# Tail of the down projection: residual rows prefetched into a larger buffer, output tiles finished in place, half-row mean squares reworked

A Trainium2 kernel in raw Bass, reviewed for correctness before it was run.

## The reference

~~~python
import jax, jax.numpy as jnp
from jax import lax
import numpy as np
D_MODEL = 1024
BATCH = 1
SEQ = 1024
DEPTH = 1
MIX_WIDTH = D_MODEL
POOL_WINDOWS = (2, 4, 8, 16)
N_POOL_GROUPS = 4
POOL_WIDTH = D_MODEL // 4
POOL_GROUP = POOL_WIDTH // N_POOL_GROUPS
CONV_WIDTH = D_MODEL // 4
CONV_HEADS = 4
CONV_K = 3
HEAD_DIM = 64
N_Q_HEADS = (D_MODEL // 2) // HEAD_DIM
N_KV_HEADS = 2
GQA_GROUP = N_Q_HEADS // N_KV_HEADS
Q_WIDTH = N_Q_HEADS * HEAD_DIM
KV_WIDTH = N_KV_HEADS * HEAD_DIM
WINDOW = 128
BLOCK = 128
IN_SIZES = (POOL_WIDTH, CONV_WIDTH, CONV_WIDTH, CONV_WIDTH, Q_WIDTH, KV_WIDTH, KV_WIDTH)
IN_WIDTH = POOL_WIDTH + 3 * CONV_WIDTH + Q_WIDTH + 2 * KV_WIDTH
D_FF = 2816
EPS = 1e-6
NEG_INF = -1e30
kernel_name = "hybrid_pool_conv_swa_sink_block"
def rms_norm(x, g):
    xf = x.astype(jnp.float32)
    y = xf * lax.rsqrt(jnp.mean(xf * xf, axis=-1, keepdims=True) + EPS)
    return (y * g.astype(jnp.float32)).astype(x.dtype)
def causal_dwconv(u, w):
    k = w.shape[0]
    s = u.shape[1]
    up = jnp.pad(u, ((0, 0), (k - 1, 0), (0, 0)))
    y = up[:, 0:s, :] * w[0]
    for j in range(1, k):
        y = y + up[:, j:j + s, :] * w[j]
    return y
def pool_mixer(u, w_grp, scale):
    bn, s, _ = u.shape
    uf = u.astype(jnp.float32)
    cs = jnp.pad(jnp.cumsum(uf, axis=1), ((0, 0), (1, 0), (0, 0)))
    cnt_base = jnp.arange(1, s + 1, dtype=jnp.int32)
    outs = []
    for g, w in enumerate(POOL_WINDOWS):
        c = cs[:, :, g * POOL_GROUP:(g + 1) * POOL_GROUP]
        lagged = jnp.pad(c, ((0, 0), (w - 1, 0), (0, 0)))[:, :s, :]
        cnt = jnp.minimum(cnt_base, w).astype(jnp.float32)
        mean = (c[:, 1:, :] - lagged) / cnt[None, :, None]
        outs.append(mean - uf[:, :, g * POOL_GROUP:(g + 1) * POOL_GROUP])
    d = jnp.stack(outs, axis=2)
    y = jnp.einsum('bsgc,gcd->bsgd', d, w_grp.astype(jnp.float32)).reshape(bn, s, POOL_WIDTH)
    return (y * scale.astype(jnp.float32)).astype(u.dtype)
def swa_sink_attention(q, k, v, sinks):
    bn, s, _ = q.shape
    nb = s // BLOCK
    qb = q.reshape(bn, nb, BLOCK, N_KV_HEADS, GQA_GROUP, HEAD_DIM)
    kb = k.reshape(bn, nb, BLOCK, N_KV_HEADS, HEAD_DIM)
    vb = v.reshape(bn, nb, BLOCK, N_KV_HEADS, HEAD_DIM)
    pad = ((0, 0), (1, 0), (0, 0), (0, 0), (0, 0))
    kk = jnp.concatenate([jnp.pad(kb, pad)[:, :nb], kb], axis=2)
    vv = jnp.concatenate([jnp.pad(vb, pad)[:, :nb], vb], axis=2)
    scores = jnp.einsum('bnqhgd,bnkhd->bnhgqk', qb, kk,
                        preferred_element_type=jnp.float32) * (HEAD_DIM ** -0.5)
    blk = jnp.arange(nb, dtype=jnp.int32)[:, None, None] * BLOCK
    qpos = blk + jnp.arange(BLOCK, dtype=jnp.int32)[None, :, None]
    kpos = blk - BLOCK + jnp.arange(2 * BLOCK, dtype=jnp.int32)[None, None, :]
    diff = qpos - kpos
    mask = (diff >= 0) & (diff < WINDOW) & (kpos >= 0)
    scores = jnp.where(mask[None, :, None, None, :, :], scores, NEG_INF)
    sink = jnp.broadcast_to(
        sinks.astype(jnp.float32).reshape(1, 1, N_KV_HEADS, GQA_GROUP, 1, 1),
        scores.shape[:-1] + (1,))
    probs = jax.nn.softmax(jnp.concatenate([scores, sink], axis=-1), axis=-1)[..., :2 * BLOCK]
    out = jnp.einsum('bnhgqk,bnkhd->bnqhgd', probs.astype(vv.dtype), vv)
    return out.reshape(bn, s, Q_WIDTH)
def setup_inputs(seed: int = 0) -> dict:
    key = jax.random.key(seed)
    ks = jax.random.split(key, 16)
    f32 = jnp.float32
    def nrm(k, shape, scale):
        return jax.random.normal(k, shape, f32) * scale
    def gain(k, width):
        return 1.0 + 0.1 * jax.random.normal(k, (DEPTH, width), f32)
    return {
        "x": nrm(ks[0], (BATCH, SEQ, D_MODEL), 1.0),
        "norm_mix_pre": gain(ks[1], D_MODEL),
        "w_in": nrm(ks[2], (DEPTH, D_MODEL, IN_WIDTH), D_MODEL ** -0.5),
        "pool_w": nrm(ks[3], (DEPTH, N_POOL_GROUPS, POOL_GROUP, POOL_GROUP), POOL_GROUP ** -0.5),
        "pool_scale": gain(ks[4], POOL_WIDTH),
        "conv_w": nrm(ks[5], (DEPTH, CONV_K, CONV_WIDTH), CONV_K ** -0.5),
        "attn_sinks": nrm(ks[6], (DEPTH, N_Q_HEADS), 0.5),
        "w_o": nrm(ks[7], (DEPTH, MIX_WIDTH, D_MODEL), MIX_WIDTH ** -0.5),
        "norm_mix_post": gain(ks[8], D_MODEL),
        "norm_ffn_pre": gain(ks[9], D_MODEL),
        "ffn_w_up": nrm(ks[10], (DEPTH, D_MODEL, 2 * D_FF), D_MODEL ** -0.5),
        "ffn_conv_w": nrm(ks[11], (DEPTH, CONV_K, 2 * D_FF), CONV_K ** -0.5),
        "ffn_conv_b": nrm(ks[12], (DEPTH, 2 * D_FF), 0.02),
        "ffn_w_down": nrm(ks[13], (DEPTH, D_FF, D_MODEL), D_FF ** -0.5),
        "norm_ffn_post": gain(ks[14], D_MODEL),
    }
def reference(x, norm_mix_pre, w_in, pool_w, pool_scale, conv_w, attn_sinks, w_o,
              norm_mix_post, norm_ffn_pre, ffn_w_up, ffn_conv_w, ffn_conv_b, ffn_w_down,
              norm_ffn_post):
    offsets = []
    acc = 0
    for sz in IN_SIZES[:-1]:
        acc += sz
        offsets.append(acc)
    for l in range(DEPTH):
        h = rms_norm(x, norm_mix_pre[l])
        proj = jnp.einsum('bsd,de->bse', h, w_in[l])
        u_pool, g_b, g_c, u_conv, q, k, v = jnp.split(proj, offsets, axis=-1)
        y_pool = pool_mixer(u_pool, pool_w[l], pool_scale[l])
        y_conv = g_b * causal_dwconv(g_c * u_conv, conv_w[l])
        y_attn = swa_sink_attention(q, k, v, attn_sinks[l])
        mix = jnp.einsum('bse,ed->bsd', jnp.concatenate([y_pool, y_conv, y_attn], axis=-1), w_o[l])
        x = x + rms_norm(mix, norm_mix_post[l])
        h = rms_norm(x, norm_ffn_pre[l])
        up = causal_dwconv(jnp.einsum('bsd,df->bsf', h, ffn_w_up[l]), ffn_conv_w[l]) + ffn_conv_b[l]
        gate, val = jnp.split(up, 2, axis=-1)
        ff = jnp.einsum('bsf,fd->bsd', jax.nn.silu(gate) * val, ffn_w_down[l])
        x = x + rms_norm(ff, norm_ffn_post[l])
    return x
_drawn_inputs = setup_inputs
def setup_inputs(seed=0):
    import zlib
    import numpy as np
    out = dict(_drawn_inputs(seed))
    spreads = {}
    factors = {'attn_sinks': 8.0, 'ffn_conv_b': 3.532}
    for name, (base, spread) in spreads.items():
        noise = np.random.default_rng([zlib.crc32(name.encode()), seed]).standard_normal(out[name].shape)
        drawn = base * np.exp(spread * noise) if base else spread * noise
        out[name] = __import__('jax').numpy.asarray(drawn.astype(out[name].dtype))
    for name, factor in factors.items():
        out[name] = (out[name] * factor).astype(out[name].dtype)
    return out
~~~

## The kernel before

This version passed the check below.

Parts that the change does not touch are left out, as marked.

~~~python
from contextlib import ExitStack
import concourse.bass as bass
import numpy as np
from concourse import mybir
F32 = mybir.dt.float32
F32R = mybir.dt.float32r
U32 = mybir.dt.uint32
ALU = mybir.AluOpType
ACT = mybir.ActivationFunctionType
AX = mybir.AxisListType
P = 128
SEQ = 1024
DM = 1024
KD = DM // P
NT = SEQ // P
HALF = 512
IN_W = 1792
NIN = IN_W // P
DFF = 2816
NF = DFF // P
HD = 64
NH = 8
EPS = 1e-6
QK_SCALE = HD ** -0.5
NEG = -1e30
PAD = 16
POOL_WINDOWS = (2, 4, 8, 16)
RAW = 4
SPLIT = 2
# ... lines 30 to 32 left out
IN_ORDER = (12, 13, 8, 9, 10, 11, 0, 1, 4, 6, 2, 5, 7, 3)
UNIT = [(b, kv) for kv in range(2) for b in range(3)]
UNIT += [(b, kv) for b in range(3, NT) for kv in range(2)]
UNITS = len(UNIT)
SLOT0 = 5
SLOTS = 2 * (NIN - SLOT0)
POOL_SLOT = (8, 10)
PLAIN = 3
SEVEN = NF - PLAIN
HK = NF // 2
DOWN_PRODUCTS = ((1, 0, True), (2, 0, False), (7, 4, True), (5, 0, True), (6, 0, False),
                 (3, 0, False), (4, 4, False))
STEPS = 7 * HK
NEGATED = 4
DOWN_RING = 6
LEAD = 2
TAIL = 4
RING = 6
ENTRY_LAST = (4, 5, 6, 7)
def build(nc, consts, x, norm_mix_pre, w_in, pool_w, pool_scale, conv_w, attn_sinks, w_o,
          norm_mix_post, norm_ffn_pre, ffn_w_up, ffn_conv_w, ffn_conv_b, ffn_w_down,
          norm_ffn_post, out):
    x2_dram = nc.dram_tensor("x2_dram", (SEQ, DM), F32, kind="Internal").ap()
    act_dram = nc.dram_tensor("act_dram", (DFF, SEQ), F32, kind="Internal").ap()
    r_dram = {i: nc.dram_tensor(f"r{i}_dram", (HK * P, HALF), F32, kind="Internal").ap()
              for i in (4, 5, 6, 7)}
    s_dram = {i: nc.dram_tensor(f"s{i}_dram", (HK * P, HALF), F32, kind="Internal").ap()
# ... lines 60 to 66 left out
    NC = consts.shape[1]
    ctx = ExitStack()
    with ctx:
        def alloc(stack, name, shape, dt=F32):
            return stack.enter_context(nc.sbuf_tensor(name, shape, dt))
        def sem(name):
            return ctx.enter_context(nc.semaphore(name))
# ... lines 74 to 77 left out
        neg_sinks = alloc(ctx, "neg_sinks", [P, NH])
        sumsq = alloc(ctx, "sumsq", [P, 32])
        meansq = alloc(ctx, "meansq", [P, 32])
        rstd = alloc(ctx, "rstd", [P, 32])
        half_sums = alloc(ctx, "half_sums", [P, 8])
        power = alloc(ctx, "power", [P, 1])
        neg_bias = alloc(ctx, "neg_bias", [P, NF])
        small = alloc(ctx, "small", [P, 2, 6, 4])
        wraw = alloc(ctx, "wraw", [P, RAW, DM])
        whi = alloc(ctx, "whi", [P, SPLIT, DM], F32R)
        wlo = alloc(ctx, "wlo", [P, SPLIT, DM], F32R)
        gain_a = alloc(ctx, "gain_a", [P, DM])
        h1 = ExitStack()
        k_hi = alloc(h1, "k_hi", [P, 2, SEQ], F32R)
# ... lines 92 to 94 left out
        h1.close()
        h1b = ExitStack()
        alloc(h1b, "under_mix_att", [P, NT * KD * P])
        mix_att = alloc(h1b, "mix_att", [P, NT, 2, 4, P])
        h1b.close()
        h2 = ExitStack()
        h2hi = alloc(h2, "h2hi", [P, NT, KD, P], F32R)
        h2lo = alloc(h2, "h2lo", [P, NT, KD, P], F32R)
        h2.close()
        h3 = ExitStack()
        ffa = alloc(h3, "ffa", [P, 4, DM])
        ffb = alloc(h3, "ffb", [P, 4, DM])
        ob = alloc(h3, "ob", [P, 4, DM])
        x2f = alloc(h3, "x2f", [P, 4, DM])
        h3.close()
        alloc(ctx, "region_h", [P, 2 * NT * KD * P])
        x1 = ExitStack()
        hhi = alloc(x1, "hhi", [P, NT, KD, P], F32R)
        hlo = alloc(x1, "hlo", [P, NT, KD, P], F32R)
        wo_hi = hhi[:].rearrange("p t k c -> p t (k c)")
        wo_lo = hlo[:].rearrange("p t k c -> p t (k c)")
        xa = ExitStack()
        xin = alloc(xa, "xin", [P, 3, DM])
        hrow_a = alloc(xa, "hrow_a", [P, 2, DM])
        xa.close()
        xb_ = ExitStack()
# ... lines 121 to 138 left out
        xc = ExitStack()
        gain_b = alloc(xc, "gain_b", [P, DM])
        mhi = alloc(xc, "mhi", [P, 2, KD, P], F32R)
        mlo = alloc(xc, "mlo", [P, 2, KD, P], F32R)
        xres = alloc(xc, "xres", [P, DM])
        x2b = alloc(xc, "x2b", [P, 2, DM])
        hrow_c = alloc(xc, "hrow_c", [P, DM])
        xc.close()
        x1.close()
        x2_ = ExitStack()
        r_hi = [alloc(x2_, f"r_hi{i}", [P, 4, 4, P], F32R) for i in range(4)]
        r_lo = [alloc(x2_, f"r_lo{i}", [P, 4, 4, P], F32R) for i in range(4)]
        w2hi = alloc(x2_, "w2hi", [P, 2, DM], F32R)
        w2lo = alloc(x2_, "w2lo", [P, 2, DM], F32R)
        w_sums = alloc(x2_, "w_sums", [P, 4, HALF])
        yg = alloc(x2_, "yg", [P, 2, SEQ])
        yv = alloc(x2_, "yv", [P, 2, SEQ])
        x2_.close()
        x2a = ExitStack()
        alloc(x2a, "under_r_made", [P, 4 * 4 * HALF])
        r_full = [alloc(x2a, f"r_full{i}", [P, 4, HALF]) for i in range(4)]
        x2a.close()
        x3_ = ExitStack()
        dhi = alloc(x3_, "dhi", [P, 2, DM], F32R)
        dlo = alloc(x3_, "dlo", [P, 2, DM], F32R)
        x3_.close()
        act_sum = cst[:, 0:HALF]
        v_chan = pool_d[:, 1, :]
        ps = ctx.enter_context(nc.psum_tensor("ps", [P, 8, HALF], F32))
        def banks(b, n=2):
            return ps[:, b:b + n, :].rearrange("p b c -> p (b c)")
        ident = cst[:, 0:P]
        free_gt = cst[:, P:2 * P]
        cur_ok = cst[:, 2 * P:3 * P]
        prev_ok = cst[:, 3 * P:4 * P]
        inv_cnt = cst[:, 4 * P:4 * P + 2 * PAD].rearrange("p (i c) -> p i c", i=2)
        inv_w = cst[:, 4 * P + 2 * PAD:4 * P + 2 * PAD + 2]
        def pool_sc(i):
# ... lines 177 to 189 left out
        gain_out_in = sem("gain_out_in")
        xin_in = [sem(f"xin_in{i}") for i in range(3)]
        xres_in = sem("xres_in")
        landed = [sem(f"w_landed{i}") for i in range(RAW)]
        x2_saved = [sem("x2_saved0"), sem("x2_saved1")]
        act_saved = [sem("act_saved0"), sem("act_saved1")]
        act_added = [sem("act_added0"), sem("act_added1")]
        sum_saved = sem("act_sums_saved")
        sum_added = sem("act_sums_added")
        w_copied = sem("down_weight_blocks_copied")
        w_summed = sem("down_weight_blocks_added")
        down_landed = [sem(f"down_landed{i}") for i in range(RAW)]
        x2_in = [sem(f"x2_in{i}") for i in range(4)]
        out_saved = [sem(f"out_saved{i}") for i in range(4)]
        w_rounded = sem("w_rounded")
        w_split = sem("w_split")
        set_ = sem("small_consts_set")
        par_turned = sem("params_transposed")
        par_ok = sem("params_ready")
        squared = sem("squares_summed")
        halves_added = sem("half_sums_added")
        ms_ready = sem("meansq_ready")
        rstd_ready = sem("rstd_ready")
        hrow_ready = sem("hrow_ready")
        turned = sem("hrow_transposed")
        ht_rounded = sem("ht_rounded")
        ht_split = sem("ht_split")
        proj_done = sem("proj_done")
        k_rounded = sem("k_rounded")
        q_rounded = sem("q_rounded")
        k_ready = sem("k_ready")
        q_ready = sem("q_ready")
        v_ready = sem("v_chan_ready")
# ... lines 223 to 280 left out
        ALL_PROJECTED = NIN + 2
# ... lines 282 to 323 left out
        def _(sp):
# ... lines 325 to 342 left out
            def load_step(s):
                i, k = divmod(s, HK)
                if s < RAW:
                    sp.wait_ge(u_split, 4 * (SEVEN - 2 + s // 2) + 4)
                else:
                    sp.wait_ge(d_split, s - RAW + 1)
# ... lines 349 to 381 left out
                      .then_inc(landed[n % RAW], 16)
            def save_act(p):
                sp.wait_ge(act_ready, p + 1)
                rows, j = slice(p * P, (p + 1) * P), p % 2
                if p < HK:
                    sp.dma_start(act_dram[rows, 0:HALF], yv[:, j, 0:HALF]).then_inc(act_saved[j], 16)
                    sp.dma_start(r_dram[7][rows, :], yv[:, j, HALF:]).then_inc(act_saved[j], 16)
                    sp.wait_ge(sum_ready, p + 1)
                    for i in (5, 6, 4):
                        sp.dma_start(r_dram[i][rows, :], act_sum).then_inc(sum_saved, 16)
                else:
                    sp.dma_start(act_dram[rows, :], yv[:, j, :]).then_inc(act_saved[j], 16)
            def load_x(t):
                if t >= 3:
                    sp.wait_ge(hrow_ready, t - 2)
                sp.dma_start(xin[:, t % 3, :], x_d[t * P:(t + 1) * P, :])\
                  .then_inc(xin_in[t % 3], 16)
            load_x(0)
            load_x(1)
            sp.dma_start(gain_a[:, :], norm_mix_pre.broadcast_to([P, DM])).then_inc(gain_in, 16)
            sp.dma_start(cst[:, :], consts).then_inc(consts_in, 16)
            load_in(0)
            load_in(1)
            load_x(2)
            for t in range(3, NT):
# ... lines 407 to 431 left out
            sp.wait_ge(pool_out, 2)
            sp.dma_start(gain_b[:, :], norm_ffn_pre.broadcast_to([P, DM]))\
              .then_inc(gains_mix_in, 16)
            sp.dma_start(xres[:, :], x_d[0:P, :]).then_inc(xres_in, 16)
            for n in range(UP0, UP0 + RAW):
                load_up(n, n % RAW, (n - UP0) // 2, (n - UP0) % 2)
            for t in range(NT):
                sp.wait_ge(x2_ready, t + 1)
                sp.dma_start(x2_dram[t * P:(t + 1) * P, :], x2b[:, t % 2, :])\
                  .then_inc(x2_saved[t % 2], 16)
                if t < NT - 1:
                    sp.dma_start(xres[:, :], x_d[(t + 1) * P:(t + 2) * P, :])\
                      .then_inc(xres_in, 16)
            sp.wait_ge(hrow_ready, 2 * NT)
            sp.dma_start(gain_a[:, :], norm_ffn_post.broadcast_to([P, DM]))\
              .then_inc(gain_out_in, 16)
            for p in range(2, NF):
                load_pair(p)
                if p >= 3:
                    save_act(p - 3)
            for s in range(RAW):
                load_step(s)
            save_act(NF - 3)
            save_act(NF - 2)
            for s in range(RAW, 2 * RAW):
                load_step(s)
            save_act(NF - 1)
            for s in range(2 * RAW, STEPS):
                load_step(s)
                if s == 3 * HK:
                    sp.wait_ge(bank_done, 4)
                    for q in x2_saved:
                        sp.wait_ge(q, 16 * NT // 2)
                    for t in range(4):
                        sp.dma_start(x2f[:, t, :], x2_dram[(4 + t) * P:(5 + t) * P, :])\
                          .then_inc(x2_in[t], 16)
            for t in range(4):
                sp.wait_ge(final, t + 1)
                sp.dma_start(out_d[(4 + t) * P:(5 + t) * P, :], ob[:, t, :]).then_inc(out_saved[t], 16)
                sp.dma_start(x2f[:, t, :], x2_dram[t * P:(t + 1) * P, :]).then_inc(x2_in[t], 16)
            for t in range(4):
                for c in range(2):
                    cols = slice(c * HALF, (c + 1) * HALF)
                    sp.wait_ge(final, 4 + 2 * t + c + 1)
                    sp.dma_start(out_d[t * P:(t + 1) * P, cols], ob[:, t, cols])\
                      .then_inc(out_saved[t], 16)
            for q in out_saved:
                sp.wait_ge(q, 48)
        @block.gpsimd
        def _(pool):
            pool.memset(power[:, :], -0.5).then_inc(set_, 1)
            pool.memset(neg_big[:, :], NEG).then_inc(set_, 1)
            pool.memset(pool_mat[:, :, :], 0.0).then_inc(set_, 1)
            def root(i, seen):
                pool.wait_ge(squared, seen)
                pool.tensor_scalar(meansq[:, i:i + 1], sumsq[:, i:i + 1], 1.0 / DM, EPS,
                                   ALU.mult, ALU.add).then_inc(ms_ready, 1)
                pool.wait_ge(ms_ready, seen)
                pool.tensor_tensor(rstd[:, i:i + 1], meansq[:, i:i + 1], power[:, :], ALU.pow)\
                    .then_inc(rstd_ready, 1)
            for i in range(NT):
# ... lines 493 to 503 left out
            pool.wait_ge(w_copied, 16 * 4)
            pool.dma_start(s_dram[1][:, :], w_down_blocks[1, 1], accum_op=ALU.add)\
                .then_inc(w_summed, 16)
            pool.dma_start(s_dram[3][:, :], w_down_blocks[1, 0], accum_op=ALU.add)\
# ... lines 508 to 513 left out
            def whole_quarter(i, out):
                hi, lo = (block_of(h, i).rearrange("p t k c -> p t (k c)") for h in (h2hi, h2lo))
                pool.tensor_tensor(r_full[out][:, :, :], hi, lo, ALU.add).then_inc(quartered, 1)
            def sum_weights(q):
                pair = PLAIN + q
# ... lines 519 to 530 left out
                pool.wait_ge(summed, 3 * q + 2)
                pool.tensor_tensor(w_sums[:, 3, :], w_sums[:, 2, :], raw[:, 1, :], ALU.add)\
                    .then_inc(summed, 1)
            pool.wait_ge(ht_split, 2 * NT)
# ... lines 535 to 537 left out
            pool.wait_ge(w_summed, 48)
            pool.dma_start(s_dram[4][:, :], s_dram[2][:, :], accum_op=ALU.add,
                           max_dma_last_dim=4 * HALF).then_inc(w_summed, 16)
            def add_act(p):
# ... lines 542 to 546 left out
                for i in (7, 6):
                    pool.dma_start(r_dram[i][rows, :], yv[:, j, HALF:], accum_op=ALU.add)\
                        .then_inc(act_added[j], 16)
                pool.wait_ge(sum_ready, p + 1)
                pool.dma_start(r_dram[4][rows, :], act_sum, accum_op=ALU.add).then_inc(sum_added, 16)
            for q in range(SEVEN):
                sum_weights(q)
                if PLAIN + q - 2 >= HK:
                    add_act(PLAIN + q - 2)
            add_act(NF - 2)
            add_act(NF - 1)
            for t in range(4):
                root(3 * NT + t, 3 * NT + 1 + t)
            for t in range(4):
                i = 3 * NT + 4 + t
                pool.wait_ge(squared, 3 * NT + 8 + t + 1)
                pool.tensor_tensor(sumsq[:, i:i + 1], half_sums[:, 2 * t:2 * t + 1],
                                   half_sums[:, 2 * t + 1:2 * t + 2], ALU.add)\
                    .then_inc(halves_added, 1)
                pool.wait_ge(halves_added, t + 1)
                pool.tensor_scalar(meansq[:, i:i + 1], sumsq[:, i:i + 1], 1.0 / DM, EPS,
                                   ALU.mult, ALU.add).then_inc(ms_ready, 1)
                pool.wait_ge(ms_ready, i + 1)
                pool.tensor_tensor(rstd[:, i:i + 1], meansq[:, i:i + 1], power[:, :], ALU.pow)\
                    .then_inc(rstd_ready, 1)
        @block.scalar
        def _(act):
            def round_weight(base, q, hi, slot):
                n = base + RAW * q
                act.wait_ge(landed[base % RAW], 16 * (base // RAW + 1 + q))
                act.activation(hi[:, slot, :], wraw[:, base % RAW, :], ACT.Copy)\
                   .then_inc(w_rounded, 1)
            def round_ring(n):
                r = n if n < W_O0 else n - KD
# ... lines 581 to 583 left out
            def square_x(t):
                act.wait_ge(xin_in[t % 3], 16 * (t // 3 + 1))
                if t >= 2:
                    act.wait_ge(turned, t - 1)
                act.activation(hrow_a[:, t % 2, :], xin[:, t % 3, :], ACT.Square,
                               accum_out=sumsq[:, t:t + 1]).then_inc(squared, 1)
            def round_h(i, hi):
                act.wait_ge(turned, i + 1)
# ... lines 592 to 644 left out
            def copy_attended(u):
                act.wait_ge(pv_done, u + 1)
                b, kv = UNIT[u]
                act.activation(mix_att[:, b, kv, 0:2, :].rearrange("p k c -> p (k c)"),
                               ps[:, 7, 0:2 * P], ACT.Copy).then_inc(pv_out, 1)
            def copy_pooled(i):
                act.wait_ge(pool_mixed, i + 1)
                act.activation(mix_pc[:, :, i, :], banks(4).rearrange("p (t c) -> p t c", t=NT),
                               ACT.Copy, scale=pool_sc(i)).then_inc(pool_out, 1)
            def evacuate(s):
                if s < 0:
# ... lines 656 to 668 left out
            def start_conv(c):
                act.wait_ge(conv_v, c + 1)
                act.activation(gate_y[:, :], conv_in[:, :], ACT.Copy,
                               scale=conv_tap(2, c)).then_inc(conv_y, 1)
            act.wait_ge(par_ok, 3)
            for u in range(UNITS):
# ... lines 675 to 717 left out
            for t in range(NT):
# ... lines 719 to 722 left out
                act.activation(x2b[:, t % 2, :], banks(src), ACT.Square,
                               accum_out=sumsq[:, NT + 2 * t:NT + 2 * t + 1]).then_inc(squared, 1)
                if t + 2 < NT:
                    round_mix(t + 2)
# ... lines 727 to 729 left out
                act.activation(hrow_c[:, :], x2b[:, t % 2, :], ACT.Square,
                               accum_out=sumsq[:, NT + 2 * t + 1:NT + 2 * t + 2])\
                   .then_inc(squared, 1)
                if t in (4, 5):
                    round_ring(UP0 + t - 4)
            round_h(2 * NT - 1, h2hi)
            def plain_step(p):
# ... lines 737 to 742 left out
                act.activation(yg[:, j, :], banks(4 * j), ACT.Identity, bias=ffn_bias(p),
                               scale=ffn_tap(2, p)).then_inc(yg_started, 1)
                act.wait_ge(up_done, 2 * p + 2)
                if p + 1 < PLAIN:
# ... lines 747 to 754 left out
            def start_silu(p):
                act.wait_ge(up_freed, 2 * p + 1)
                act.activation(yg[:, p % 2, :], yg[:, p % 2, :], ACT.Silu).then_inc(silu_done, 1)
            def round_difference(i):
                act.wait_ge(r_made, i + 1)
# ... lines 760 to 762 left out
            def round_entry(q, i):
                pair = PLAIN + q
                before = 4 * q + i - RING
                if before >= 0:
                    act.wait_ge(seven_done, 7 * (before // 4) + ENTRY_LAST[before % 4])
                elif (4 * q + i) % RING >= 2:
                    act.wait_ge(up_done, 2 * PLAIN)
# ... lines 770 to 780 left out
            def keep(q, which):
                pair = PLAIN + q
                g0, g1, v0, v1 = pair_banks(pair)
                act.wait_ge(seven_done, 7 * q + which + 1)
                if which == 0:
                    act.wait_ge(act_ready, pair - 1)
# ... lines 787 to 789 left out
                out = (yg[:, pair % 2, 0:HALF], yg[:, pair % 2, HALF:], yv[:, pair % 2, 0:HALF])[which]
                act.activation(out, ps[:, (v0, g1, v0)[which], :], ACT.Copy).then_inc(kept, 1)
            def start_gate(q):
                pair = PLAIN + q
                act.wait_ge(seven_done, 7 * q + 6)
                act.wait_ge(folded, 3 * q + 3)
                act.activation(yg[:, pair % 2, :], banks(4 * (pair % 2)), ACT.Identity,
                               bias=ffn_bias(pair), scale=ffn_tap(2, pair)).then_inc(yg_started, 1)
            def start_value(q):
                pair = PLAIN + q
                act.wait_ge(seven_done, 7 * q + 7)
                act.wait_ge(folded, 3 * q + 3)
                act.activation(yv[:, pair % 2, :], banks(4 * (pair % 2) + 2), ACT.Identity,
                               bias=neg_bias[:, pair:pair + 1], scale=ffn_tap(2, pair + NF))\
                   .then_inc(yv_started, 1)
            def round_step(s):
                i = s // HK
                before = s - DOWN_RING
                if s < 2:
                    act.wait_ge(seven_done, 7 * (SEVEN - 2) + 6 + s)
                elif s < 4:
                    act.wait_ge(seven_done, 7 * (SEVEN - 1) + 2 + s)
                elif s < DOWN_RING:
                    act.wait_ge(seven_done, 7 * SEVEN)
                elif before % HK >= HK - LEAD:
                    act.wait_ge(bank_done, 4 * (before // HK + 1))
                else:
                    act.wait_ge(step_done, (HK - LEAD) * (before // HK) + before % HK + 1)
                act.wait_ge(down_landed[step_raw(s)], 32 * (s // RAW + 1))
                hi, raw = step_place(s, False), wraw[:, step_raw(s), :]
                if i == NEGATED:
                    act.activation(hi[:, 0:HALF], raw[:, 0:HALF], ACT.Copy, scale=-1.0)
                    act.activation(hi[:, HALF:], raw[:, HALF:], ACT.Copy).then_inc(d_rounded, 1)
                else:
                    act.activation(hi, raw, ACT.Copy).then_inc(d_rounded, 1)
            def copy_product(i, t):
                out = {0: ffb[:, t, 0:HALF], 1: ffa[:, t, 0:HALF], 3: ffa[:, t, HALF:]}[i]
                act.wait_ge(bank_done, 4 * i + t + 1)
                act.activation(out, ps[:, t, :], ACT.Copy).then_inc(part_copied, 1)
            def square(src, total, seen):
                if seen > 0:
                    act.wait_ge(squared, 3 * NT + seen)
                act.activation(src[1], src[0], ACT.Square, accum_out=total).then_inc(squared, 1)
            for q in x2_saved:
                act.wait_ge(q, 16 * NT // 2)
            act.wait_ge(neg_ready, 1)
            plain_step(0)
            plain_step(1)
            round_difference(0)
            round_entry(0, 0)
            round_entry(0, 1)
            round_difference(1)
            plain_step(2)
            round_difference(2)
            round_entry(0, 2)
            round_entry(0, 3)
            round_difference(3)
            for q in range(SEVEN):
                if q >= 1:
                    start_value(q - 1)
                    start_silu(PLAIN + q - 1)
                if q + 1 < SEVEN:
                    round_entry(q + 1, 0)
                for which in range(3):
                    keep(q, which)
                if q + 1 < SEVEN:
                    for i in range(1, 4):
                        round_entry(q + 1, i)
# ... lines 858 to 860 left out
                start_gate(q)
            start_value(SEVEN - 1)
            start_silu(NF - 1)
            for s in range(4, STEPS):
                i, k = divmod(s, HK)
                if k == LEAD and i - 1 in (0, 1, 3):
                    for t in range(4):
                        copy_product(i - 1, t)
                if i == 6 and LEAD <= k < LEAD + 4:
                    t = k - LEAD
                    act.wait_ge(part_added, 12 + t + 1)
                    square((ffb[:, t, :], yg[:, 0, :]), sumsq[:, 3 * NT + t:3 * NT + t + 1], t)
                round_step(s)
            for t in range(4):
                square((ffa[:, t, 0:HALF], yg[:, 0, 0:HALF]), half_sums[:, 2 * t:2 * t + 1], 4 + t)
            for t in range(4):
                act.wait_ge(bank_done, 24 + t + 1)
                square((ps[:, 4 + t, :], yg[:, 0, 0:HALF]), half_sums[:, 2 * t + 1:2 * t + 2], 8 + t)
        @block.vector
        def _(dve):
            steps = [0]
            def finish_step(instruction):
                instruction.then_inc(dve_step, 1)
                steps[0] = steps[0] + 1
                dve.wait_ge(dve_step, steps[0])
            def low_weight(base, q, hi, lo, slot):
                n = base + RAW * q
                dve.wait_ge(w_rounded, n + 1)
                dve.tensor_tensor(lo[:, slot, :], wraw[:, base % RAW, :], hi[:, slot, :],
                                  ALU.subtract).then_inc(w_split, 1)
# ... lines 891 to 893 left out
            def norm_x(t):
# ... lines 895 to 897 left out
                dve.scalar_tensor_tensor(hrow_a[:, t % 2, :], xin[:, t % 3, :], rstd[:, t:t + 1],
                                         gain_a[:, :], ALU.mult, ALU.mult)\
                   .then_inc(hrow_ready, 1)
            def low_h(i, hi, lo):
# ... lines 902 to 935 left out
            dve.wait_ge(par_turned, 1)
            dve.tensor_copy(par_a[:, :], ps[:, 6, 0:4 * NF + 8]).then_inc(par_ok, 1)
            dve.tensor_copy(par_b[:, :], ps[:, 7, 0:4 * NF]).then_inc(par_ok, 1)
            dve.wait_ge(par_ok, 3)
            dve.tensor_scalar(neg_bias[:, :], par_b[:, 3 * NF:4 * NF], -1.0, None, ALU.mult)\
# ... lines 941 to 987 left out
            def mask_probs(u):
# ... lines 989 to 996 left out
                last.then_inc(p_masked, 1)
            def trailing_sum(dst, src, by, rows=slice(0, P)):
                finish_step(dve.tensor_tensor(dst[rows, PAD:], src[rows, PAD:],
                                            src[rows, PAD - by:PAD + SEQ - by], ALU.add))
# ... lines 1001 to 1024 left out
            def conv_step(s):
# ... lines 1026 to 1030 left out
                if s == 4:
                    gate_conv(0, take(7 + s), slice(0, NT))
            def gate_conv(c, src, tiles):
                as_tiles = "p (t c) -> p t c"
                dve.tensor_tensor(mix_pc[:, tiles, 2 + c, :],
# ... lines 1036 to 1100 left out
            for t in range(NT):
# ... lines 1102 to 1104 left out
                dve.scalar_tensor_tensor(rows, banks(wo_bank(t)), rstd[:, i:i + 1], gain_a[:, :],
                                         ALU.mult, ALU.mult).then_inc(wo_norm, 1)
                dve.wait_ge(wo_norm, t + 1)
                dve.wait_ge(xres_in, 16 * (t + 1))
                dve.tensor_tensor(rows, rows, xres[:, :], ALU.add).then_inc(x2_ready, 1)
                if t + 2 < NT:
                    low_mix(t + 2)
# ... lines 1112 to 1114 left out
                dve.scalar_tensor_tensor(hrow_c[:, :], rows, rstd[:, i + 1:i + 2], gain_b[:, :],
                                         ALU.mult, ALU.mult).then_inc(hrow_ready, 1)
                if t in (4, 5):
                    low_ring(UP0 + t - 4)
            low_h(2 * NT - 1, h2hi, h2lo)
            def add_taps(y, src, f):
                finish_step(dve.scalar_tensor_tensor(y[:, 1:], src[:, :SEQ - 1], ffn_tap(1, f),
                                                   y[:, 1:], ALU.mult, ALU.add))
                dve.scalar_tensor_tensor(y[:, 2:], src[:, :SEQ - 2], ffn_tap(0, f), y[:, 2:],
                                         ALU.mult, ALU.add).then_inc(up_freed, 1)
            def low_step(s):
                dve.wait_ge(d_rounded, s + 1)
# ... lines 1127 to 1140 left out
            def gate_value(p, sign):
# ... lines 1142 to 1145 left out
                if p < HK:
                    dve.scalar_tensor_tensor(y[:, near], y[:, near], sign, g[:, near],
                                             ALU.mult, ALU.mult)
                    dve.scalar_tensor_tensor(y[:, far], y[:, far], -sign, g[:, far],
                                             ALU.mult, ALU.mult).then_inc(act_ready, 1)
                else:
                    dve.scalar_tensor_tensor(y, y, sign, g, ALU.mult, ALU.mult)\
# ... lines 1153 to 1156 left out
                dve.tensor_tensor(act_sum, y[:, far], y[:, near],
                                  ALU.add if p < HK else ALU.subtract).then_inc(sum_ready, 1)
            def plain_step(p):
                if p + 1 < PLAIN:
# ... lines 1161 to 1173 left out
            def low_entry(q, i):
# ... lines 1175 to 1181 left out
                else:
                    dve.wait_ge(summed, 3 * q + 3)
                    src = w_sums[:, 2 * i - 2:2 * i, :]
                dve.tensor_tensor(lo, src, hi, ALU.subtract).then_inc(u_split, 1)
            def fold(q, which):
                pair = PLAIN + q
                g0, g1, v0, v1 = pair_banks(pair)
                dve.wait_ge(seven_done, 7 * q + 4 + which)
                dve.wait_ge(kept, 3 * q + 1 + which)
                part = (yg[:, pair % 2, 0:HALF], yg[:, pair % 2, HALF:], yv[:, pair % 2, 0:HALF])[which]
                dve.tensor_tensor(ps[:, (g0, v1, g1)[which], :], ps[:, (g0, v0, g1)[which], :], part,
                                  ALU.add).then_inc(folded, 1)
            plain_step(0)
            dve.wait_ge(quartered, 2)
# ... lines 1196 to 1237 left out
            def add_product(i, t):
                left, right = ffb[:, t, 0:HALF], ffb[:, t, HALF:]
                dve.wait_ge(bank_done, 4 * i + t + 1)
                if i == 2:
                    dve.wait_ge(part_copied, t + 1)
                    dve.tensor_tensor(right, ps[:, 4 + t, :], left, ALU.add).then_inc(part_added, 1)
                elif i == 4:
                    dve.wait_ge(part_added, 4 + 2 * t)
                    dve.scalar_tensor_tensor(right, ps[:, t, :], -1.0, right, ALU.mult, ALU.subtract)\
                       .then_inc(part_added, 1)
                    dve.wait_ge(part_added, 4 + 2 * t + 1)
                    dve.wait_ge(part_copied, 8 + t + 1)
                    dve.scalar_tensor_tensor(ps[:, 4 + t, :], right, -1.0, ffa[:, t, HALF:],
                                             ALU.mult, ALU.subtract).then_inc(part_added, 1)
                else:
                    dve.tensor_tensor(left, ps[:, t, :], left, ALU.add).then_inc(part_added, 1)
            def finish_tile(t):
                dve.wait_ge(rstd_ready, 3 * NT + t + 1)
                finish_step(dve.scalar_tensor_tensor(ob[:, t, :], ffb[:, t, :],
                                                   rstd[:, 3 * NT + t:3 * NT + t + 1],
                                                   gain_a[:, :], ALU.mult, ALU.mult))
                dve.wait_ge(x2_in[t], 16)
                dve.tensor_tensor(ob[:, t, :], ob[:, t, :], x2f[:, t, :], ALU.add).then_inc(final, 1)
            dve.wait_ge(gain_out_in, 16)
            for s in range(4, STEPS):
                i, k = divmod(s, HK)
                if k == LEAD and i - 1 in (2, 4, 5):
                    for t in range(4):
                        add_product(i - 1, t)
                low_step(s)
                if i == 6 and LEAD + 2 <= k < LEAD + 6:
                    finish_tile(k - LEAD - 2)
            for t in range(4):
                dve.wait_ge(out_saved[t], 16)
                dve.tensor_tensor(ob[:, t, 0:HALF], ffa[:, t, 0:HALF], gain_a[:, 0:HALF], ALU.mult)
            for t in range(4):
                i = 3 * NT + 4 + t
                dve.wait_ge(squared, 3 * NT + 8 + t + 1)
                finish_step(dve.scalar_tensor_tensor(ob[:, t, HALF:], ps[:, 4 + t, :], -1.0,
                                                   gain_a[:, HALF:], ALU.mult, ALU.mult))
                dve.wait_ge(rstd_ready, i + 1)
                dve.wait_ge(x2_in[t], 32)
                for c in range(2):
                    cols = slice(c * HALF, (c + 1) * HALF)
                    dve.scalar_tensor_tensor(ob[:, t, cols], ob[:, t, cols],
                                             rstd[:, i:i + 1], x2f[:, t, cols],
                                             ALU.mult, ALU.add).then_inc(final, 1)
        @block.tensor
        def _(pe):
            def product(acc, w_hi, w_lo, x_hi, x_lo, first, last, looped=False):
                pe.matmul(acc, w_hi, x_hi, start=first, stop=False, skip_group_check=looped)
                pe.matmul(acc, w_hi, x_lo, start=False, stop=False, skip_group_check=looped)
                return pe.matmul(acc, w_lo, x_hi, start=False, stop=last,
                                 skip_group_check=looped)
            def turn(i, rows):
                pe.wait_ge(hrow_ready, i + 1)
                b, _ = turn_banks(i)
                for k in range(KD):
                    last = pe.transpose(ps[:, b + k // 4, (k % 4) * P:(k % 4 + 1) * P],
                                        rows[:, k * P:(k + 1) * P], ident)
                last.then_inc(turned, 1)
# ... lines 1299 to 1302 left out
            def channels(acc_bank, slot, hi, lo, tiles, ks=range(KD)):
                acc = ps[:, acc_bank, :].rearrange("p (t c) -> p t c", t=4)
                acc = acc[:, tiles.start % 4:(tiles.stop - 1) % 4 + 1, :]
                for k in ks:
# ... lines 1307 to 1483 left out
            def seventh(q, s, i, half, hi, lo, bank, fresh):
# ... lines 1485 to 1487 left out
                for k in range(4):
                    w = slice(k * P, (k + 1) * P)
                    last = product(acc, w_hi[:, half, w], w_lo[:, half, w], hi[:, :, k, :],
                                   lo[:, :, k, :], fresh and k == 0, k == 3, True)
                last.then_inc(seven_done, 1)
            for q in range(SEVEN):
                pair = PLAIN + q
# ... lines 1495 to 1523 left out
            for i, (_, bank, fresh) in enumerate(DOWN_PRODUCTS):
# ... lines 1525 to 1527 left out
                for ks in groups:
                    for t in range(4):
# ... lines 1530 to 1539 left out
                        if ks[-1] == HK - 1:
                            last.then_inc(bank_done, 1)
                    if ks[-1] < HK - 1:
                        last.then_inc(step_done, len(ks))
_INS = ["x", "norm_mix_pre", "w_in", "pool_w", "pool_scale", "conv_w", "attn_sinks", "w_o",
# ... lines 1545 to 1557 left out
def kernel(**inputs):
# ... lines 1559 to 1563 left out
    args = [nc.dram_tensor(name, a.shape, F32, kind="ExternalInput").ap()
            for name, a in arrays.items()]
    out = nc.dram_tensor("out_0", (1, SEQ, DM), F32, kind="ExternalOutput").ap()
# ... lines 1567 to 1570 left out
~~~

## The change

The change shortens the end of the kernel. `ob` is dropped and the output rows are finished in place in `ffb` and `ffa`. `x2f` grows to all eight row tiles, in space freed by the up-projection quarters, and its loads are spread over the down-projection steps so that none remains at the end. For the last four tiles the scalar engine scales its squares by `DM ** -0.5` and EPS is added early to the first half's mean, so GpSimd needs one add and one power per tile. Meanwhile the vector engine applies the gain to the PSUM half as soon as its bank is complete.

~~~diff
--- before.py
+++ after.py
@@ -103,10 +103,8 @@
         h2.close()
         h3 = ExitStack()
         ffa = alloc(h3, "ffa", [P, 4, DM])
         ffb = alloc(h3, "ffb", [P, 4, DM])
-        ob = alloc(h3, "ob", [P, 4, DM])
-        x2f = alloc(h3, "x2f", [P, 4, DM])
         h3.close()
         alloc(ctx, "region_h", [P, 2 * NT * KD * P])
         x1 = ExitStack()
         hhi = alloc(x1, "hhi", [P, NT, KD, P], F32R)
@@ -160,8 +158,9 @@
         x2a.close()
         x3_ = ExitStack()
         dhi = alloc(x3_, "dhi", [P, 2, DM], F32R)
         dlo = alloc(x3_, "dlo", [P, 2, DM], F32R)
+        x2f = alloc(x3_, "x2f", [P, NT, DM])
         x3_.close()
         act_sum = cst[:, 0:HALF]
         v_chan = pool_d[:, 1, :]
         ps = ctx.enter_context(nc.psum_tensor("ps", [P, 8, HALF], F32))
@@ -198,17 +197,17 @@
         sum_added = sem("act_sums_added")
         w_copied = sem("down_weight_blocks_copied")
         w_summed = sem("down_weight_blocks_added")
         down_landed = [sem(f"down_landed{i}") for i in range(RAW)]
-        x2_in = [sem(f"x2_in{i}") for i in range(4)]
+        x2_in = [sem(f"x2_in{i}") for i in range(NT)]
         out_saved = [sem(f"out_saved{i}") for i in range(4)]
         w_rounded = sem("w_rounded")
         w_split = sem("w_split")
         set_ = sem("small_consts_set")
         par_turned = sem("params_transposed")
         par_ok = sem("params_ready")
         squared = sem("squares_summed")
-        halves_added = sem("half_sums_added")
+        halves_ready = sem("half_means_ready")
         ms_ready = sem("meansq_ready")
         rstd_ready = sem("rstd_ready")
         hrow_ready = sem("hrow_ready")
         turned = sem("hrow_transposed")
@@ -390,8 +389,11 @@
                     for i in (5, 6, 4):
                         sp.dma_start(r_dram[i][rows, :], act_sum).then_inc(sum_saved, 16)
                 else:
                     sp.dma_start(act_dram[rows, :], yv[:, j, :]).then_inc(act_saved[j], 16)
+            def load_x2(i):
+                t = (i + 4) % NT
+                sp.dma_start(x2f[:, t, :], x2_dram[t * P:(t + 1) * P, :]).then_inc(x2_in[t], 16)
             def load_x(t):
                 if t >= 3:
                     sp.wait_ge(hrow_ready, t - 2)
                 sp.dma_start(xin[:, t % 3, :], x_d[t * P:(t + 1) * P, :])\
@@ -457,24 +459,22 @@
                 load_step(s)
             save_act(NF - 1)
             for s in range(2 * RAW, STEPS):
                 load_step(s)
-                if s == 3 * HK:
-                    sp.wait_ge(bank_done, 4)
+                if s == 2 * HK:
+                    sp.wait_ge(seven_done, 7 * SEVEN)
                     for q in x2_saved:
                         sp.wait_ge(q, 16 * NT // 2)
-                    for t in range(4):
-                        sp.dma_start(x2f[:, t, :], x2_dram[(4 + t) * P:(5 + t) * P, :])\
-                          .then_inc(x2_in[t], 16)
+                if s >= 2 * HK and s % 4 == 0 and (s - 2 * HK) // 4 < NT:
+                    load_x2((s - 2 * HK) // 4)
             for t in range(4):
                 sp.wait_ge(final, t + 1)
-                sp.dma_start(out_d[(4 + t) * P:(5 + t) * P, :], ob[:, t, :]).then_inc(out_saved[t], 16)
-                sp.dma_start(x2f[:, t, :], x2_dram[t * P:(t + 1) * P, :]).then_inc(x2_in[t], 16)
+                sp.dma_start(out_d[(4 + t) * P:(5 + t) * P, :], ffb[:, t, :]).then_inc(out_saved[t], 16)
             for t in range(4):
                 for c in range(2):
                     cols = slice(c * HALF, (c + 1) * HALF)
                     sp.wait_ge(final, 4 + 2 * t + c + 1)
-                    sp.dma_start(out_d[t * P:(t + 1) * P, cols], ob[:, t, cols])\
+                    sp.dma_start(out_d[t * P:(t + 1) * P, cols], ffa[:, t, cols])\
                       .then_inc(out_saved[t], 16)
             for q in out_saved:
                 sp.wait_ge(q, 48)
         @block.gpsimd
@@ -556,17 +556,14 @@
             add_act(NF - 2)
             add_act(NF - 1)
             for t in range(4):
                 root(3 * NT + t, 3 * NT + 1 + t)
+            pool.wait_ge(halves_ready, 1)
             for t in range(4):
                 i = 3 * NT + 4 + t
                 pool.wait_ge(squared, 3 * NT + 8 + t + 1)
-                pool.tensor_tensor(sumsq[:, i:i + 1], half_sums[:, 2 * t:2 * t + 1],
-                                   half_sums[:, 2 * t + 1:2 * t + 2], ALU.add)\
-                    .then_inc(halves_added, 1)
-                pool.wait_ge(halves_added, t + 1)
-                pool.tensor_scalar(meansq[:, i:i + 1], sumsq[:, i:i + 1], 1.0 / DM, EPS,
-                                   ALU.mult, ALU.add).then_inc(ms_ready, 1)
+                pool.tensor_tensor(meansq[:, i:i + 1], half_sums[:, 4 + t:4 + t + 1],
+                                   half_sums[:, t:t + 1], ALU.add).then_inc(ms_ready, 1)
                 pool.wait_ge(ms_ready, i + 1)
                 pool.tensor_tensor(rstd[:, i:i + 1], meansq[:, i:i + 1], power[:, :], ALU.pow)\
                     .then_inc(rstd_ready, 1)
         @block.scalar
@@ -825,12 +822,13 @@
             def copy_product(i, t):
                 out = {0: ffb[:, t, 0:HALF], 1: ffa[:, t, 0:HALF], 3: ffa[:, t, HALF:]}[i]
                 act.wait_ge(bank_done, 4 * i + t + 1)
                 act.activation(out, ps[:, t, :], ACT.Copy).then_inc(part_copied, 1)
-            def square(src, total, seen):
+            def square(src, total, seen, scale=1.0):
                 if seen > 0:
                     act.wait_ge(squared, 3 * NT + seen)
-                act.activation(src[1], src[0], ACT.Square, accum_out=total).then_inc(squared, 1)
+                act.activation(src[1], src[0], ACT.Square, scale=scale, accum_out=total)\
+                   .then_inc(squared, 1)
             for q in x2_saved:
                 act.wait_ge(q, 16 * NT // 2)
             act.wait_ge(neg_ready, 1)
             plain_step(0)
@@ -871,12 +869,14 @@
                     act.wait_ge(part_added, 12 + t + 1)
                     square((ffb[:, t, :], yg[:, 0, :]), sumsq[:, 3 * NT + t:3 * NT + t + 1], t)
                 round_step(s)
             for t in range(4):
-                square((ffa[:, t, 0:HALF], yg[:, 0, 0:HALF]), half_sums[:, 2 * t:2 * t + 1], 4 + t)
+                square((ffa[:, t, 0:HALF], yg[:, 0, 0:HALF]), half_sums[:, t:t + 1], 4 + t,
+                       DM ** -0.5)
             for t in range(4):
                 act.wait_ge(bank_done, 24 + t + 1)
-                square((ps[:, 4 + t, :], yg[:, 0, 0:HALF]), half_sums[:, 2 * t + 1:2 * t + 2], 8 + t)
+                square((ps[:, 4 + t, :], yg[:, 0, 0:HALF]), half_sums[:, 4 + t:4 + t + 1], 8 + t,
+                       DM ** -0.5)
         @block.vector
         def _(dve):
             steps = [0]
             def finish_step(instruction):
@@ -1252,13 +1252,14 @@
                 else:
                     dve.tensor_tensor(left, ps[:, t, :], left, ALU.add).then_inc(part_added, 1)
             def finish_tile(t):
                 dve.wait_ge(rstd_ready, 3 * NT + t + 1)
-                finish_step(dve.scalar_tensor_tensor(ob[:, t, :], ffb[:, t, :],
+                finish_step(dve.scalar_tensor_tensor(ffb[:, t, :], ffb[:, t, :],
                                                    rstd[:, 3 * NT + t:3 * NT + t + 1],
                                                    gain_a[:, :], ALU.mult, ALU.mult))
-                dve.wait_ge(x2_in[t], 16)
-                dve.tensor_tensor(ob[:, t, :], ob[:, t, :], x2f[:, t, :], ALU.add).then_inc(final, 1)
+                dve.wait_ge(x2_in[4 + t], 16)
+                dve.tensor_tensor(ffb[:, t, :], ffb[:, t, :], x2f[:, 4 + t, :], ALU.add)\
+                   .then_inc(final, 1)
             dve.wait_ge(gain_out_in, 16)
             for s in range(4, STEPS):
                 i, k = divmod(s, HK)
                 if k == LEAD and i - 1 in (2, 4, 5):
@@ -1266,21 +1267,22 @@
                         add_product(i - 1, t)
                 low_step(s)
                 if i == 6 and LEAD + 2 <= k < LEAD + 6:
                     finish_tile(k - LEAD - 2)
+            dve.wait_ge(squared, 3 * NT + 8)
             for t in range(4):
-                dve.wait_ge(out_saved[t], 16)
-                dve.tensor_tensor(ob[:, t, 0:HALF], ffa[:, t, 0:HALF], gain_a[:, 0:HALF], ALU.mult)
+                dve.tensor_tensor(ffa[:, t, 0:HALF], ffa[:, t, 0:HALF], gain_a[:, 0:HALF], ALU.mult)
+            dve.tensor_scalar(half_sums[:, 0:4], half_sums[:, 0:4], EPS, None, ALU.add)               .then_inc(halves_ready, 1)
             for t in range(4):
                 i = 3 * NT + 4 + t
-                dve.wait_ge(squared, 3 * NT + 8 + t + 1)
-                finish_step(dve.scalar_tensor_tensor(ob[:, t, HALF:], ps[:, 4 + t, :], -1.0,
-                                                   gain_a[:, HALF:], ALU.mult, ALU.mult))
+                dve.wait_ge(bank_done, 24 + t + 1)
+                dve.scalar_tensor_tensor(ffa[:, t, HALF:], ps[:, 4 + t, :], -1.0,
+                                         gain_a[:, HALF:], ALU.mult, ALU.mult)
                 dve.wait_ge(rstd_ready, i + 1)
-                dve.wait_ge(x2_in[t], 32)
+                dve.wait_ge(x2_in[t], 16)
                 for c in range(2):
                     cols = slice(c * HALF, (c + 1) * HALF)
-                    dve.scalar_tensor_tensor(ob[:, t, cols], ob[:, t, cols],
+                    dve.scalar_tensor_tensor(ffa[:, t, cols], ffa[:, t, cols],
                                              rstd[:, i:i + 1], x2f[:, t, cols],
                                              ALU.mult, ALU.add).then_inc(final, 1)
         @block.tensor
         def _(pe):
~~~

## The check

The check is the build for the chip, then a run in the instruction-level simulator with its race detector on. The run must end, and the outputs must be finite and agree with the reference within bounds. The ways it can end:

A. it passes
B. a data race: two accesses to the same memory (SBUF, PSUM or DRAM) that nothing orders, a PSUM bank conflict among them
C. a semaphore race: a wait that different increments can meet, or an increment or clear that is not ordered with a wait and can change what the wait sees
D. deadlock or hang: instructions wait on each other for ever, whether the build finds the cycle, the simulator stops, or the run times out
E. NaN or inf turns up in an output or on the way
F. wrong values: finite, but they differ from the reference by more than the check allows
G. a read of memory that was never written or still holds another tile's data, or an access out of bounds
H. the build refuses the kernel: no space, an operand or instruction that the hardware rules do not allow, or a check of the builder such as low-precision accumulation
I. the chip stops the program with an error

## The review, before the run

**Placement of `x2f`.** In `x3_`, `dhi` and `dlo` take 16 KiB and `x2f` takes 32 KiB, so it covers bytes 16 to 48 KiB. That is `r_hi2`, `r_hi3`, `r_lo0` and `r_lo1`. `w2hi` starts at 64 KiB and `yg` at 88 KiB, so both are clear of it. The last readers of the covered area are the seventh products, and `sp.wait_ge(seven_done, 7 * SEVEN)` precedes every load. Total space does not grow. Safe.

**Load schedule.** HK is 11, so the guard runs at s = 22. Loads fall at s = 24, 28, …, 52 with index 0 to 7, giving tiles 4, 5, 6, 7, 0, 1, 2, 3. Each `x2_in` receives 16 once and is waited at 16. `x2_saved` is waited before the first load. At s = 22 `load_step` has already needed `d_split` of 19, so the guard cannot block. Safe.

**`ffb` in place.** The ACT square reads `ffb[:, t, :]`. Then `squared`, GpSimd's root and `rstd_ready` lead to `finish_tile`, so the overwrite follows the read. `finish_step` separates the multiply from the add, and the store waits on `final`. Safe.

**`ffa` left half.** `dve.wait_ge(squared, 3 * NT + 8)` puts the in-place gain after the four squares. The count is 24 + 4 + 4 = 32, which is right. The later read is ordered through `halves_ready`, GpSimd and `rstd_ready`. Safe.

**Means.** Square with scale `DM ** -0.5` sums to x²/DM. EPS enters once, in columns 0 to 3, and columns 4 to 7 stay separate. `ms_ready` and `rstd_ready` still gain one per tile and reach i + 1. `out_saved` still reaches 48 and `final` reaches 12. No wait cycle appears: ACT's squares need nothing from the new DVE tail. Numerics look right.

**Last loop, PSUM.** ACT waits `bank_done, 24 + t + 1` and squares `ps[:, 4 + t, :]`. DVE now also waits only `bank_done, 24 + t + 1` and reads the same bank on all partitions. The old `dve.wait_ge(squared, 3 * NT + 8 + t + 1)` kept DVE behind ACT. That multiply has no data need of `squared`, so the wait appears to have been there for bank order. The Trainium skill's PSUM page counts two engines reading one bank and quadrant at once as a collision, with wrong data. Nothing now orders the two reads.

**Last loop, `ffa` right half.** This is the place that deserves the least trust. The multiply writes `ffa[:, t, HALF:]` and has lost both its `finish_step` and any increment. Two instructions later, column half c = 1 reads those bytes on the same engine.

The waits between are `rstd_ready, i + 1` and `x2_in[t], 16`. The first descends from `halves_ready`, which DVE raised before this multiply, and from ACT's squares. The second comes from DMAs issued at s = 40 to 52. Neither proves that the multiply has completed. The c = 0 instruction stands between, but it is not a wait.

The Trainium skill's VectorE page says the drain does not make a same-engine read after write safe, though it found one intervening operation enough on silicon. Elsewhere this kernel orders such pairs explicitly. `add_product` waits on its own `part_added, 4 + 2 * t` for a `right` written many DVE instructions earlier. That suggests the detector demands a semaphore even at a distance.

Both doubtful places are unordered accesses. It passes only if the detector accepts same-engine program order across one instruction and also ignores reads against reads on a bank. The computed values would likely be correct in the simulator.

A 0.26, B 0.68, C 0.01, D 0.01, E 0.005, F 0.015, G 0.01, H 0.01, I 0.00.

Forecast: B

## The result

The version failed with a data race.

~~~text
PsumBankConflict: PSUM bank conflict (core 0): Activation READ(ps) and the earlier DVE READ(ps) both use PSUM bank 4, partitions 0-31, and nothing orders them: the earlier instruction is DVE instruction #678 and engine Activation is only synchronized with DVE instructions through #672. Two engines may not access one 2048-byte PSUM bank within the same 32-partition quadrant at the same time, reads included and whether or not their bytes overlap (here partitions 0-127 on DVE and 0-127 on Activation): the bank is one single-ported RAM per partition and the hardware does not arbitrate. On trn2 the NEFF runs to completion and NRT reports TRAINIUM_NC_ERROR_TYPE_PSUM_COLLISION (NRT_EXEC_COMPLETED_WITH_ERR, code 1004), a colliding read can return corrupted data and a colliding Activation or DVE write is mostly dropped; measured for every pairing of a PE write, an Activation read or write and a DVE read or write in one block, clean across quadrants and across banks. Order the two with a semaphore wait, or put them on different banks. (neuron-cc's scheduler fences such pairs, in a pass concourse does not run; Tile serializes the accesses to each PSUM bank.)
Prior Instruction I-3787 : DVE TensorScalarPtr wait:S[down_banks_done]>=25 out=[dt.float32@ffa_set+512:[[4096, 128], [1, 512]]] in=[dt.float32@ps_set+2048:[[4096, 128], [1, 512]], -1, dt.float32@gain_a_set+512:[[1024, 128], [1, 512]]] op0=AluOpType.mult reverse0=False op1=AluOpType.mult reverse1=False apply_transpose=False is_tensor_scalar_addr=False is_scalar_tensor_tensor=True is_tensor_tensor_scan=False negate_second_output=False 
Current Instruction I-2284 : ACT Activation wait:S[squares_summed]>=32 out=[dt.float32@yg_set:[[2048, 128], [1, 512]], dt.float32@half_sums_set+4:[[8, 128], [1, 1]]] in=[dt.float32@ps_set+2048:[[4096, 128], [1, 512]], 0, 0.03125, 0] func=ActivationFunctionType.Square  update:S[squares_summed]++1
~~~

## The repair

A later version passed the same check. Against the failing version:

~~~diff
--- before.py
+++ after.py
@@ -1265,24 +1265,25 @@
                 if k == LEAD and i - 1 in (2, 4, 5):
                     for t in range(4):
                         add_product(i - 1, t)
                 low_step(s)
                 if i == 6 and LEAD + 2 <= k < LEAD + 6:
                     finish_tile(k - LEAD - 2)
             dve.wait_ge(squared, 3 * NT + 8)
             for t in range(4):
                 dve.tensor_tensor(ffa[:, t, 0:HALF], ffa[:, t, 0:HALF], gain_a[:, 0:HALF], ALU.mult)
-            dve.tensor_scalar(half_sums[:, 0:4], half_sums[:, 0:4], EPS, None, ALU.add)               .then_inc(halves_ready, 1)
+            dve.tensor_scalar(half_sums[:, 0:4], half_sums[:, 0:4], EPS, None, ALU.add)\
+               .then_inc(halves_ready, 1)
             for t in range(4):
                 i = 3 * NT + 4 + t
-                dve.wait_ge(bank_done, 24 + t + 1)
-                dve.scalar_tensor_tensor(ffa[:, t, HALF:], ps[:, 4 + t, :], -1.0,
-                                         gain_a[:, HALF:], ALU.mult, ALU.mult)
+                dve.wait_ge(squared, 3 * NT + 8 + t + 1)
+                finish_step(dve.scalar_tensor_tensor(ffa[:, t, HALF:], ps[:, 4 + t, :], -1.0,
+                                                   gain_a[:, HALF:], ALU.mult, ALU.mult))
                 dve.wait_ge(rstd_ready, i + 1)
                 dve.wait_ge(x2_in[t], 16)
                 for c in range(2):
                     cols = slice(c * HALF, (c + 1) * HALF)
                     dve.scalar_tensor_tensor(ffa[:, t, cols], ffa[:, t, cols],
                                              rstd[:, i:i + 1], x2f[:, t, cols],
                                              ALU.mult, ALU.add).then_inc(final, 1)
         @block.tensor
         def _(pe):
~~~

## Why

Both engines read the finished PSUM half `ps[:, 4 + t, :]` in the tail. ACT squares it after `act.wait_ge(bank_done, 24 + t + 1)`. Before the change, DVE took the same bank only after `dve.wait_ge(squared, 3 * NT + 8 + t + 1)`, so after ACT's square of that tile. The change replaced this with `dve.wait_ge(bank_done, 24 + t + 1)`. One increment from PE now releases both readers.

The message fits t = 0 on both sides. The DVE instruction carries `S[down_banks_done]>=25`, which is 24 + 0 + 1, and reads `ps_set+2048`, which is 4 × 512, or bank 4. It writes `ffa_set+512`, the right half of tile 0. The ACT instruction carries `S[squares_summed]>=32`, which is 24 + 8, and reads the same offset. Its scale of 0.03125 is 1024 to the power -0.5, and it writes `half_sums_set+4`. It is therefore the first square of the second group.

The sequence is as follows. ACT completes the four `ffa` squares, which brings `squared` to 32. DVE passes `dve.wait_ge(squared, 3 * NT + 8)`, issues four gain multiplies and the EPS add, and waits for `bank_done` 25. ACT waits for the same 25. In the simulated run the DVE read came first. ACT had no later knowledge of DVE, since it was synchronized only through #672.

The six positions from #672 to #678 fit four multiplies, the EPS add and this read, with #672 the last `low_step` instruction. ACT would know of that one through PE. Part of `low_step` is left out of the print.

Tiles 1 to 3 have the same gap. DVE reaches tile t after `rstd_ready` for tile t - 1, which proves ACT's square of tile t - 1 but not of tile t. The message names tile 0 alone, so this is by reading only.

The repair restores `dve.wait_ge(squared, 3 * NT + 8 + t + 1)`, values 33 to 36. Only ACT raises `squared` here, one square at a time. The value 33 + t therefore means that the square of tile t is done. ACT had itself waited for `bank_done`, so DVE needs no separate wait for PE. The two reads can no longer overlap. That is a cure, not a way of quieting the check, and its price is that DVE's multiply starts after ACT's square.

The repair also puts `finish_step` back around the multiply. That orders the write of `ffa[:, t, HALF:]` before the c = 1 instruction reads those bytes. It has no part in the reported conflict. Whether the checker would have raised that pair next is not shown, because both lines were restored in one repair. No run with the `squared` wait alone restored is shown. The split of the `tensor_scalar` line is layout only.

The repaired version keeps the rest of the change: `x2f` in `x3_`, the spread loads, the in-place `ffb` and `ffa` tiles and the new means. Since it passes, none of those was at fault under this check.

## On a chip

The fault could do harm on a chip: the Trainium skill's PSUM page reports a ScalarE read against a VectorE read of one bank and quadrant as a `PSUM_COLLISION`, with status 1004 and mostly wrong data for colliding readers. The code releases both reads from one increment, so an overlap is possible, and it could spoil the sums of squares or the output half; no chip run of this kernel is shown.

## The review in hindsight

The forecast was right, and the deciding step was in "Last loop, PSUM": "DVE now also waits only `bank_done, 24 + t + 1` and reads the same bank on all partitions", followed by "Nothing now orders the two reads". That is the reported pair, found by comparing the new wait with the one it replaced and asking what else the old one had ordered.

The ranking was off. The review gave the `ffa` right half as "the place that deserves the least trust", and that is not what the tool reported, though the report does not clear it, since the bank reads come earlier in the run. For that pair it had found an intervening instruction and a measurement that made harm on silicon less likely. For the bank it had a stated rule that covers reads against reads. The stronger case should have come first. The closing hedge that the detector might ignore "reads against reads on a bank" was a fair doubt about the detector, since that rule answers for the chip and does not say what the detector checks.

The other sections, on space, loads, in-place tiles and counts, are consistent with the repaired version, which keeps all of them and passes.

## What to carry to other kernels

When a wait is replaced by an earlier one because the data is ready sooner, list everything the old wait ordered, including accesses to the same PSUM bank that share no data dependence. Two engines that only read one bank and quadrant still need an order between them. If both wait for the same producer's increment, that increment orders each after the producer and leaves the two unordered with each other.
